# A change to a kernel

A Trainium2 kernel in raw Bass. Each change is traced through the code before it is run; then its result is given, and at the end why.

## The inputs

From the reference program:

~~~python
D_MODEL = 1024
BATCH = 1
SEQ = 512
DEPTH = 2
DEC_BATCH = 8
DEC_SEQ = 1
PAST_LEN = 256
PAGE_SIZE = 128
N_A = DEPTH // 2
N_B = DEPTH - N_A
HEAD_DIM = 64
N_HEADS = D_MODEL // (2 * HEAD_DIM)
QK_DIM = N_HEADS * 2 * HEAD_DIM
V_DIM = N_HEADS * 2 * HEAD_DIM
D_FF = ((8 * D_MODEL // 3 + 255) // 256) * 256
CONV_WIDTH = 31
ROPE_THETA = 10000.0
Q_BLOCK = 128
EPS = 1e-6
LAMBDA_STD = 0.1
kernel_name = "yoco_conformer_diffattn_step"
_drawn_inputs = setup_inputs
def setup_inputs(seed: int = 0) -> dict:
    key = jax.random.key(seed)
    ks = jax.random.split(key, 32)
    n_pages = PAST_LEN // PAGE_SIZE
    n_pool = (DEC_BATCH * n_pages * 5) // 4
    f32 = jnp.float32
    nrm = lambda k, shape, s: jax.random.normal(k, shape, f32) * s
    gain = lambda k, shape: 1.0 + 0.02 * jax.random.normal(k, shape, f32)
    page_table = jax.random.permutation(ks[5], n_pool)[:DEC_BATCH * n_pages]
    page_table = page_table.reshape(DEC_BATCH, n_pages).astype(jnp.int32)
    return {
        "x_prompt": nrm(ks[0], (BATCH, SEQ, D_MODEL), 1.0),
        "x_sample": nrm(ks[1], (DEC_BATCH, DEC_SEQ, D_MODEL), 1.0),
        "state_conv": nrm(ks[2], (N_A, DEC_BATCH, CONV_WIDTH - 1, D_MODEL), 0.5),
        "cache_k": nrm(ks[3], (n_pool, PAGE_SIZE, N_HEADS, 2 * HEAD_DIM), 1.0),
        "cache_v": nrm(ks[4], (n_pool, PAGE_SIZE, N_HEADS, 2 * HEAD_DIM), 1.0),
        "page_table": page_table,
        "norm_ffn": gain(ks[6], (DEPTH, 2, D_MODEL)),
        "ffn_w_in": nrm(ks[7], (DEPTH, 2, D_MODEL, 2 * D_FF), D_MODEL ** -0.5),
        "ffn_w_out": nrm(ks[8], (DEPTH, 2, D_FF, D_MODEL), D_FF ** -0.5),
        "norm_mix": gain(ks[9], (DEPTH, D_MODEL)),
        "conv_w_in": nrm(ks[10], (N_A, D_MODEL, 2 * D_MODEL), D_MODEL ** -0.5),
        "conv_b_in": nrm(ks[11], (N_A, 2 * D_MODEL), 0.02),
        "conv_dw": nrm(ks[12], (N_A, CONV_WIDTH, D_MODEL), CONV_WIDTH ** -0.5),
        "conv_dw_b": nrm(ks[13], (N_A, D_MODEL), 0.02),
        "conv_ln_g": gain(ks[14], (N_A, D_MODEL)),
        "conv_ln_b": nrm(ks[15], (N_A, D_MODEL), 0.02),
        "conv_w_out": nrm(ks[16], (N_A, D_MODEL, D_MODEL), D_MODEL ** -0.5),
        "conv_b_out": nrm(ks[17], (N_A, D_MODEL), 0.02),
        "kv_norm": gain(ks[18], (D_MODEL,)),
        "w_kv": nrm(ks[19], (D_MODEL, QK_DIM + V_DIM), D_MODEL ** -0.5),
        "w_q": nrm(ks[20], (N_B, D_MODEL, QK_DIM), D_MODEL ** -0.5),
        "lambda_q1": nrm(ks[21], (N_B, HEAD_DIM), LAMBDA_STD),
        "lambda_k1": nrm(ks[22], (N_B, HEAD_DIM), LAMBDA_STD),
        "lambda_q2": nrm(ks[23], (N_B, HEAD_DIM), LAMBDA_STD),
        "lambda_k2": nrm(ks[24], (N_B, HEAD_DIM), LAMBDA_STD),
        "subln_g": gain(ks[25], (N_B, 2 * HEAD_DIM)),
        "w_o": nrm(ks[26], (N_B, V_DIM, D_MODEL), V_DIM ** -0.5),
        "norm_final": gain(ks[27], (D_MODEL,)),
    }
def setup_inputs(seed=0):
    import zlib
    import numpy as np
    out = dict(_drawn_inputs(seed))
    spreads = {}
    factors = {'norm_ffn': 3.76,
     'norm_mix': 2.667,
     'conv_b_in': 2.754,
     'conv_ln_g': 3.259,
     'conv_ln_b': 2.867,
     'kv_norm': 2.906,
     'lambda_q1': 4.077,
     'lambda_k1': 6.874,
     'subln_g': 41.346,
     'norm_final': 9.702,
     'conv_b_out': 5.392}
    for name, (base, spread) in spreads.items():
        noise = np.random.default_rng([zlib.crc32(name.encode()), seed]).standard_normal(out[name].shape)
        drawn = base * np.exp(spread * noise) if base else spread * noise
        out[name] = __import__('jax').numpy.asarray(drawn.astype(out[name].dtype))
    for name, factor in factors.items():
        out[name] = (out[name] * factor).astype(out[name].dtype)
    return out
~~~

## The kernel

This version passes the check below. Parts that the changes do not touch are left out, as marked.

~~~python
import math
from contextlib import ExitStack
import numpy as np
import concourse.bass as bass
from concourse import mybir
from concourse.alu_op_type import AluOpType as ALU
F32 = mybir.dt.float32
F32R = mybir.dt.float32r
BF16 = mybir.dt.bfloat16
I32 = mybir.dt.int32
ACT = mybir.ActivationFunctionType
AX = mybir.AxisListType
P = 128
D = 1024
KD = D // P
SEQ = 512
NS = 8
T = SEQ + NS
# ... lines 19 to 21 left out
HEADS = 8
HD = 64
# ... lines 24 to 33 left out
NEG = -1.0e30
# ... lines 35 to 40 left out
NVEC = _at
C_ID, C_ROT, C_MASK, C_PAIR, C_EVEN, C_ODD = 0, P, 2 * P, 3 * P, 3 * P + HD, 3 * P + HD + 1
NCST = C_ODD + 1
# ... lines 44 to 50 left out
def plan(w_in, w_out, c_in, c_out, w_kv, w_q, w_o):
# ... lines 52 to 57 left out
    def square(w):
        v = w.rearrange("(k p) (m c) -> p m k c", p=P, c=P)
        return lambda g, c: v[:, 4 * g + c, :, :]
# ... lines 61 to 63 left out
    phases = (ffn(0) + [Phase("conv_in", KD, 2 * KD, 1, pair(c_in[0], 1)), Phase("conv_out", KD, KD, 1, square(c_out[0]))]
              + ffn(1) + [Phase("k", KD, KD, 1, square(w_kv[:, 0:D])), Phase("v", KD, KD, 1, square(w_kv[:, D:2 * D]))]
              + ffn(2) + [Phase("q", KD, KD, 1, square(w_q[0])), Phase("o", KD, KD, 1, square(w_o[0]))] + ffn(3))
    chunk = unit = pairs = h = sets = 0
    for ph in phases:
        ph.chunk0, ph.unit0, ph.pair0, ph.h0 = chunk, unit, pairs, h
        chunk += ph.chunks
# ... lines 71 to 73 left out
        if ph.kind in ("up", "conv_in", "k", "q"):
# ... lines 75 to 78 left out
    for a, b in zip(phases, phases[1:]):
        a.next = b
    return phases
def trunk(nc, xT, vec_d, cst_d, rope_d, lam_d, stateT, state, cache_k, cache_v, pages, w_in, w_out, c_in, c_out,
          w_kv, w_q, w_o, y_d, conv_d, new_state_d, k_d, v_d, vs_d):
    q_dram = nc.dram_tensor("q_dram", (NS, D), F32, kind="Internal").ap()
    phases = plan(w_in, w_out, c_in, c_out, w_kv, w_q, w_o)
    KIND = {}
    for ph in phases:
        KIND.setdefault(ph.kind, []).append(ph)
    last_phase = phases[-1]
    with ExitStack() as ctx:
        def sb(name, shape, dt=F32):
            return ctx.enter_context(nc.sbuf_tensor(name, shape, dt))
        def sem(name):
            return ctx.enter_context(nc.semaphore(name))
        cursor = [-(-nc.sbuf_base // 32) * 32]
        top = cursor[0]
        def place(name, shape, dt=F32, at=None):
            size = int(np.prod(shape[1:])) * (2 if dt == BF16 else 4)
            if at is None:
# ... lines 100 to 113 left out
        acc = place("acc", [P, T])
        sq = place("sq", [P, 2, T])
# ... lines 116 to 118 left out
        vec = place("vec", [P, NVEC])
        cst = place("cst", [P, NCST])
        ones_d = place("ones_d", [P, P])
        ident_b = place("ident_b", [P, P], BF16)
        mask_b = place("mask_b", [P, P], BF16)
# ... lines 124 to 142 left out
        def over(base, size, items):
            made, at = [], base
            for name, shape in items:
                made.append(place(name, shape, at=at))
                at = where[name][1]
            assert at <= base + size, (items, at - base - size)
            return made
# ... lines 150 to 187 left out
        squared = sem("squared")
        sq_used = sem("sq_used")
        acc_copied = sem("acc_copied")
        summed = sem("summed")
        mean_done = sem("mean_done")
        var_done = sem("var_done")
        var_read = sem("var_read")
        inv_made = sem("inv_made")
        spread_done = sem("spread_done")
        rstd_made = sem("rstd_made")
        inputs = sem("inputs")
        in_state = sem("in_state")
        in_rope = [sem("in_rope_k"), sem("in_rope_q")]
        const_done = sem("const_done")
        lam_step = sem("lam_step")
        rot_done = sem("rot_done")
        cos_done = sem("cos_done")
        sin_done = sem("sin_done")
        rope_done = sem("rope_done")
        v_turned = sem("v_turned")
        v_copied = sem("v_copied")
        vs_copied = sem("vs_copied")
        kv_out = sem("kv_out")
        out_done = sem("out_done")
        glu_done = sem("glu_done")
        tap_made = sem("tap_made")
        tap_added = sem("tap_added")
        tapped = sem("tapped")
        diag_made = sem("diag_made")
        pe_tapped = sem("pe_tapped")
        joined = sem("joined")
        conv_done = sem("conv_done")
        centred = sem("centred")
        ln_scaled = sem("ln_scaled")
# ... lines 222 to 228 stand in the diff
        qb_full = [sem(f"qb_full{s}") for s in range(2)]
        v_page_used = sem("v_page_used")
        scores_done = sem("scores_done")
        max_done = sem("max_done")
        exp_done = sem("exp_done")
        a_done = sem("a_done")
        aT_done = sem("aT_done")
        aT_copied = sem("aT_copied")
        o_done = sem("o_done")
# ... lines 238 to 240 left out
        o_hi_made = sem("o_hi_made")
        o_lo_made = sem("o_lo_made")
        kprod_done = sem("kprod_done")
        kred_done = sem("kred_done")
        d_new, d_scores, d_max, d_exp, d_weights = (sem(n) for n in ("d_new", "d_scores", "d_max", "d_exp", "d_weights"))
        d_turned, d_turned_read, d_out, d_squared, d_stat, d_normed = (
            sem(n) for n in ("d_turned", "d_turned_read", "d_out", "d_squared", "d_stat", "d_normed"))
        d_inv, d_spread = sem("d_inv"), sem("d_spread")
        d_cleared, d_av_copied, d_av_turned = sem("d_cleared"), sem("d_av_copied"), sem("d_av_turned")
# ... lines 250 to 256 stand in the diff
        def groups(engine, ph, body, first=False, last=False):
            a, b = int(first), ph.groups - int(last)
            if ph.groups <= 2:
                a = b = ph.groups
                for g in range(a):
                    body(g)
                return
            if first:
                body(0)
# ... lines 266 to 269 left out
        def wait_then_address(engine, semaphore, value):
            engine.wait_ge(semaphore, value)
            if not isinstance(value, int):
                engine.wait_ge(inputs, N_IN)
        def coming(ph, g, c):
            if c < 2:
                return ph, g, c + 2
            if isinstance(g, int) and g == ph.groups - 1:
                return (ph.next, 0, c - 2) if ph.next else None
            return ph, g + 1, c - 2
        def col(name, i):
            at = VEC[name] + i
            return vec[:, at:at + 1] if isinstance(at, int) else vec[:, bass.ds(at, 1)]
        def at(tensor, m):
            return tensor[:, m, :] if isinstance(m, int) else tensor[:, bass.ds(m, 1), :].rearrange("p a t -> p (a t)")
# ... lines 285 to 288 left out
        SUMS_BEFORE = {("down", 0): KD, ("conv_out", 0): 2 * KD, ("down", 1): 3 * KD, ("down", 2): 4 * KD,
# ... lines 290 to 294 left out
        STEPS = HEADS * (SEQ // P)
# ... lines 296 to 298 left out
        def shares(m):
            return LAST_TAPS if isinstance(m, int) and m == KD - 1 else (DVE_TAPS, POOL_TAPS, PE_TAPS)
        def diagonal(m, i):
            return diag[:, (m + i // PE_TAPS) % 2 if isinstance(m, int) else m, i % PE_TAPS, :]
        def fresh(ph):
            return ph.kind in ("up", "conv_in", "k", "q") and not (ph.kind == "up" and ph.j == 2)
        @block.sync
        def _(sp):
            def load_chunk(ph, g, c):
                n = ph.chunk0 + 4 * g + c
                if not (isinstance(n, int) and n < 4):
                    wait_then_address(sp, weights_ready, n - 3)
                dst = raw[:, c, 0:ph.tiles * P].rearrange("p (k c) -> p k c", c=P)
                sp.dma_start(dst, ph.weights(g, c)).then_inc(raw_full[c], 16)
            def page_of(i, cache):
                pg = sp.value_load(pages_s[0:1, i:i + 1], min_val=0, max_val=NPOOL - 1)
                return cache[bass.ds(pg, 1), :, :].rearrange("a t f -> (a t) f")
            def load_page(i):
                if i >= len(K_SLOTS):
                    sp.wait_ge(kprod_done, i - len(K_SLOTS) + 1)
                s = i % len(K_SLOTS)
                sp.dma_start(K_SLOTS[s], page_of(i, cache_k)).then_inc(k_page_full[s], 16)
            def load_q(b):
                if b >= 2:
                    sp.wait_ge(kprod_done, NPG * (b - 1))
                sp.dma_start(qb[:, b % 2, :], q_dram[b:b + 1, :].broadcast_to([P, D])).then_inc(qb_full[b % 2], 16)
            def load_v_page(i):
                if i == 0:
                    sp.wait_ge(kprod_done, NS * NPG)
                if i >= len(V_SLOTS):
                    sp.wait_ge(v_page_used, i - len(V_SLOTS) + 1)
# ... lines 330 to 339 stand in the diff
            sp.dma_start(lam_row[0:1, :, :], lam_d).then_inc(inputs, 16)
            sp.dma_start(pages_s[0:1, :], pages).then_inc(inputs, 16)
            load_chunk(first_chunk, 0, 2)
            load_chunk(first_chunk, 0, 3)
            for ph in phases:
                if ph.kind == "o":
                    for c in range(4):
                        load_chunk(ph, 0, c)
                    sp.wait_ge(chunk_used, ph.chunk0)
                    sp.wait_ge(rope_done, 2 * KD)
                    for i in range(NS * NPG):
                        load_page(i)
                        if i == 1:
                            sp.wait_ge(q_stored, 16)
# ... lines 354 to 358 left out
                        load_chunk(ph, 1, c)
                elif ph.kind == "conv_in":
                    for g in range(ph.groups):
                        for c in range(4):
                            load_chunk(ph, g, c)
                else:
                    groups(sp, ph, lambda g: [load_chunk(ph, g, c) for c in range(4)
                                              if not (ph is first_chunk and isinstance(g, int))], first=ph is first_chunk)
            sp.wait_ge(kv_out, N_KV_OUT)
# ... lines 368 to 374 stand in the diff
                slot = c % 2 if ph.per == 1 else c // 2
                pe.wait_ge(weights_ready, n + 1)
                if part == 0 and not (isinstance(u, int) and u < 2):
# ... lines 378 to 385 stand in the diff
                    elif ph.kind == "conv_out":
                        hi, lo, need = h_hi[:, MIX + kk], h_lo[:, MIX + kk], (h_ready, ph.h0 - KD + kk + 1)
                    elif ph.kind == "o":
                        hi, lo, need = h_hi[:, MIX + kk], h_lo[:, MIX + kk], (o_lo_made, HEADS + 1)
                    else:
                        hi, lo, need = xg_hi[:, kk], xg_lo[:, kk], (xg_ready, KD * ph.set + kk + 1)
                    if opening:
                        pe.wait_ge(*need)
                    for i, (w, m) in enumerate(((w_hi, hi), (w_hi, lo), (w_lo, hi))):
                        for s in range(2):
                            mm = nc.tensor.matmul(unit[slot][:, s, :], w[:, c % 2, k * P:(k + 1) * P],
                                                  m[:, s * HALF:(s + 1) * HALF], start=kk == 0 and i == 0,
                                                  stop=kk == ph.per * ph.tiles - 1 and i == 2)
                mm.then_inc(chunk_used, 1)
            def mean(m, src, out):
                for s in range(2):
                    mm = nc.tensor.matmul(out[:, s, :], ones_d[:, :], src[:, s * HALF:(s + 1) * HALF],
# ... lines 403 to 418 left out
            def layer_norm(made):
                tap_products(KD - 1)
                for m in range(KD - 3, KD):
                    mm = conv_mean(m)
                mm.then_inc(mean_done, 1)
                pe.wait_ge(rstd_made, made)
                for m in range(KD):
                    pe.wait_ge(squared, 2 * KD + m + 1)
                    mean(m, sq[:, m % 2, :], ps_stat).then_inc(sq_used, 1)
                pe.wait_ge(acc_copied, 1)
                for i, b in enumerate(BLOCKS):
                    mm = nc.tensor.matmul(ps_all[:, 6, i:i + 1], acc[:, b:b + P], cst[:, C_ID:C_ID + 1], start=True, stop=True)
# ... lines 431 to 436 stand in the diff
                for i, b in enumerate(BLOCKS):
                    mm = nc.tensor.matmul(ps_var[:, i:i + 1], acc[:, b:b + P], ones_d[:, 0:1], start=True, stop=True)
                mm.then_inc(var_done, 1)
            def spread(made):
                pe.wait_ge(inv_made, made)
                for i, b in enumerate(BLOCKS):
                    half, at_b = divmod(b, HALF)
                    mm = nc.tensor.matmul(ps_stat[:, half, at_b:at_b + P], inv[:, i:i + 1].broadcast_to([P, P]),
                                          cst[:, C_ID:C_ID + P], start=True, stop=True)
                mm.then_inc(spread_done, 1)
            def rotate(r, u):
# ... lines 448 to 450 left out
                for s in range(2):
                    mm = nc.tensor.matmul(ps_rot[:, s, :], cst[:, C_ROT:C_ROT + P],
                                          t_gate[:, r % 2, s * HALF:(s + 1) * HALF], start=True, stop=True)
                mm.then_inc(rot_done, 1)
            def turn_v(m):
# ... lines 456 to 460 left out
                for t in range(SEQ // P):
                    mm = nc.tensor.transpose(ps_all[:, 6, t * P:(t + 1) * P], t_gate[:, m % 2, t * P:(t + 1) * P],
                                             cst[:, C_ID:C_ID + P])
                mm.then_inc(v_turned, 1)
            def scores(s):
# ... lines 466 to 469 left out
                for c in range(2):
                    rows = slice(c * HD, (c + 1) * HD)
                    nc.tensor.matmul(ps_all[:, 2 * (s % 2) + c, 0:keys], qT[rows, h, t * P:(t + 1) * P],
                                     kT[rows, h, 0:keys], start=True, stop=False)
                for c in range(2):
                    mm = nc.tensor.matmul(ps_all[:, 2 * (s % 2) + c, keys - P:keys], ident_b[:, :], mask_b[:, :],
                                          start=False, stop=True)
                mm.then_inc(scores_done, 1)
            def turn_a(s):
                pe.wait_ge(a_done, s + 1)
                if s >= 2:
                    pe.wait_ge(aT_copied, s - 1)
                for k in range(s % (SEQ // P) + 1):
                    mm = nc.tensor.transpose(ps_all[:, 4 + s % 2, k * P:(k + 1) * P],
                                             at_n[:, s % 2, k * P:(k + 1) * P], cst[:, C_ID:C_ID + P])
                mm.then_inc(aT_done, 1)
# ... lines 486 to 495 left out
            def head_stat(h):
# ... lines 497 to 499 left out
                for t in range(SEQ // P):
                    mm = nc.tensor.matmul(ps_all[:, 7, t:t + 1], sq[:, 0, t * P:(t + 1) * P], ones_d[:, 0:1], start=True, stop=True)
                mm.then_inc(o_stat, 1)
            def head_spread(h):
                pe.wait_ge(o_inv, h + 1)
                for t in range(SEQ // P):
                    mm = nc.tensor.matmul(ps_all[:, 7, t * P:(t + 1) * P], inv[:, t:t + 1].broadcast_to([P, P]),
                                          cst[:, C_ID:C_ID + P], start=True, stop=True)
                mm.then_inc(o_spread, 1)
            def turn_q():
                for h in range(HEADS):
                    mm = nc.tensor.transpose(ps_all[0:NS, 4 + h // 4, h % 4 * P:(h % 4 + 1) * P], qT[:, h, SEQ:T],
                                             cst[:, C_ID:C_ID + P])
                mm.then_inc(q_turned, 1)
            def sample_scores():
# ... lines 515 to 517 left out
                for g in range(NPG):
                    nc.tensor.transpose(ps_all[:, 7, g * P:(g + 1) * P], s_dec[:, g].rearrange("p b j -> p (b j)"),
                                        cst[:, C_ID:C_ID + P])
                nc.tensor.matmul(ps_all[:, 7, PAST:PAST + 1], z_dec[:, :, :, :].rearrange("p b h c -> p (b h c)"),
                                 ones_d[:, 0:1], start=True, stop=True).then_inc(d_scores, 1)
            def turn_samples():
                pe.wait_ge(o_normed, TURN_AT // 4)
                pe.wait_ge(d_weights, 1)
                for g in range(NPG):
                    nc.tensor.matmul(ps_all[:, 7, g * HD:(g + 1) * HD], p_dec[:, g * P:(g + 1) * P],
                                     cst[:, C_PAIR:C_PAIR + HD], start=True, stop=True)
                nc.tensor.matmul(ps_all[:, 7, 2 * HD:3 * HD], p_dec[:, PAST:PAST + 1].broadcast_to([P, P]),
                                 cst[:, C_PAIR:C_PAIR + HD], start=True, stop=True).then_inc(d_turned, 1)
            def sample_values(i):
                b, g = divmod(i, NPG)
                weights = at_dec[:, g].rearrange("p b c -> p (b c)")[:, b * HD:(b + 1) * HD]
                pe.wait_ge(v_page_full[i % len(V_SLOTS)], 16 * (i // len(V_SLOTS) + 1))
                for c in range(2):
                    mm = nc.tensor.matmul(ps_all[0:HD, 2 + c, :], weights, V_SLOTS[i % len(V_SLOTS)][:, c * SEQ:(c + 1) * SEQ],
                                          start=i == 0, stop=i == NS * NPG - 1)
                mm.then_inc(v_page_used, 1)
            def attention():
                pe.wait_ge(rope_done, 2 * KD)
                turn_q()
                pe.wait_ge(drained, Q0 + KD)
                pe.wait_ge(in_kt, 16)
                pe.wait_ge(const_done, 4)
                scores(0)
                scores(1)
                pe.wait_ge(q_copied, 1)
# ... lines 548 to 559 stand in the diff
                            pe.wait_ge(d_exp, 1)
                        if s == TURN_AT + 2:
                            pe.wait_ge(d_turned_read, 1)
                        head_stat(h)
                    if t == 1 and 0 <= h < HEADS:
                        head_spread(h)
                    if s == SCORES_AT:
                        sample_scores()
                    if s == TURN_AT:
                        turn_samples()
                    if s >= STEPS:
                        for i in range(*((0, 6), (6, 10), (10, NS * NPG))[s - STEPS]):
                            sample_values(i)
                pe.wait_ge(d_av_copied, 2)
                for h in range(HEADS):
                    mm = nc.tensor.matmul(ps_all[:, 0, h * NS:(h + 1) * NS], av[:, h * P:(h + 1) * P],
                                          cst[0:HD, C_ID + h:C_ID + HD:HEADS], start=True, stop=True)
                mm.then_inc(d_av_turned, 1)
                pe.wait_ge(d_squared, 1)
                nc.tensor.matmul(ps_all[0:HD, 3, 0:1], dec_sq[:, :], ones_d[:, 0:1], start=True, stop=True
                                 ).then_inc(d_stat, 1)
# ... lines 581 to 587 stand in the diff
                if fresh(ph):
                    sums += KD
# ... lines 590 to 601 stand in the diff
                        elif ph.kind == "q":
                            rotate(KD + r, Q0 + r)
                        elif ph.kind == "v" and r >= 0:
                            turn_v(r)
                        if ph.kind == "conv_in" and c % 2:
                            m = 2 * g + c // 2
                            if m >= 1:
                                tap_products(m - 1)
                            if m >= 3:
                                conv_mean(m - 3)
# ... lines 612 to 616 left out
                made += fresh(ph)
                if ph is phases[0]:
# ... lines 619 to 628 left out
                elif ph.kind == "conv_in":
                    layer_norm(made)
                    made += 1
            variance(sums + KD, (rstd_made, made))
            spread(made + 1)
        @block.scalar
        def _(act):
            squares = [0]
            def round_hi(ph, g, c):
                n = ph.chunk0 + 4 * g + c
                act.wait_ge(raw_full[c], 16 * (ph.chunk0 // 4 + g + 1))
                if not (isinstance(n, int) and n < 2):
                    act.wait_ge(chunk_used, n - 1)
                w = ph.tiles * P
                nc.scalar.activation(w_hi[:, c % 2, 0:w], raw[:, c, 0:w], ACT.Copy).then_inc(hi_made, 1)
            def ahead(ph, g, c):
                to = coming(ph, g, c)
                if to:
# ... lines 647 to 665 stand in the diff
            nc.scalar.activation(lam_s[0:1, 2:4], lam_s[0:1, 0:2], ACT.Exp).then_inc(lam_step, 1)
            act.dma_start(new_state_d, state[:, 1:CW - 1, :]).then_inc(out_done, 16)
            def up(ph):
                def body(g):
                    for q in range(2):
                        u, p = ph.unit0 + 4 * g + 2 * q, ph.pair0 + 2 * g + q
                        ahead(ph, g, 2 * q)
                        act.wait_ge(drained, u + 1)
                        nc.scalar.activation(t_act[:, q, :], t_gate[:, q, :], ACT.Silu).then_inc(act_done, 1)
                        ahead(ph, g, 2 * q + 1)
                        wait_then_address(act, drained, u + 2)
                        if isinstance(g, int) and g == 0 and q == 0 and ph.j in (1, 2):
# ... lines 678 to 681 left out
                        nc.scalar.activation(at(h_hi, 2 * g + q), t_out[:, q, :], ACT.Copy).then_inc(h_hi_made, 1)
                groups(act, ph, body, first=True, last=True)
            def residual(ph):
                key = (ph.kind, ph.j)
                sums = SUMS_BEFORE[key]
                def body(g):
                    for c in range(4):
                        ahead(ph, g, c)
                        if c % ph.per == ph.per - 1:
                            m = (4 * g + c) if ph.per == 1 else 2 * g + c // 2
                            act.wait_ge(summed, sums + m - 1)
                            wait_then_address(act, drained, ph.unit0 + m + 1)
                            if SET_AFTER[key] is not None:
                                nc.scalar.activation(at(xg_hi, m), at(x, m), ACT.Copy, scale=gain(SET_AFTER[key], m)
                                                     ).then_inc(xg_hi_made, 1)
                            slot = (c if ph.per == 1 else c // 2) % 2
                            nc.scalar.activation(sq[:, slot, :], at(x, m), ACT.Square).then_inc(squared, 1)
                groups(act, ph, body, last=True)
            def conv_in(ph):
# ... lines 701 to 704 left out
                def diagonals(m, slot, first, count):
                    v, p, _ = shares(m)
                    for i in range(first, first + count):
                        nc.scalar.activation(diagonal(slot, i), cst[:, C_ID:C_ID + P], ACT.Copy,
                                             scale=col("dw", KD * (v + p + i) + m)).then_inc(diag_made, 1)
                def body(g):
                    for q in range(2):
                        m = 2 * g + q
                        following = None if isinstance(m, int) and m == KD - 1 else (g + q, 1 - q)
                        v, count, n = shares(m)
                        act.wait_ge(glu_done, m + 1)
                        for i in range(count):
                            if following and i == MID_HI:
                                ahead(ph, following[0], 2 * following[1])
                            if following and i == MID_GATE:
                                sigmoid(*following)
                                ahead(ph, following[0], 2 * following[1] + 1)
                                if not (isinstance(m, int) and m == 0):
# ... lines 723 to 730 left out
                            elif not (isinstance(m, int) and m == 0):
                                last = POOL_TAPS - 1 - (POOL_TAPS - 1 - i) % 3
                                wait_then_address(act, tap_added, (POOL_TAPS - 1) * (m - 1) + last)
                            nc.scalar.activation(tap[:, i % 3, :], glu[:, q, j:j + SEQ], ACT.Copy,
# ... lines 735 to 740 left out
                act.wait_ge(summed, 2 * KD)
                for m in range(KD):
# ... lines 743 to 745 left out
                    nc.scalar.activation(sq[:, m % 2, :], conv[:, m, :], ACT.Square).then_inc(squared, 1)
                act.dma_start(conv_d, tail[:, :, :]).then_inc(out_done, 16)
                for m in range(KD):
# ... lines 749 to 752 left out
                    nc.scalar.activation(h_hi[:, MIX + m, :], t_act[:, m % 2, :], ACT.Copy).then_inc(h_hi_made, 1)
# ... lines 754 to 765 left out
            def store_v(m):
                act.wait_ge(v_turned, m + 1)
                nc.scalar.activation(v_tok[:, m, :], ps_all[:, 6, :], ACT.Copy).then_inc(v_copied, 1)
# ... lines 769 to 783 left out
            def attention():
# ... lines 785 to 795 left out
                nc.scalar.activation(kprod[0:NS, :].rearrange("p (a c) -> p a c", a=2), ps_all[0:NS, 4:6, :], ACT.Copy
# ... lines 797 to 800 left out
                for s in range(STEPS + 5):
                    if s + 1 < STEPS:
                        exps(s + 1)
                    if s < STEPS:
                        keys = (s % 4 + 1) * P
                        act.wait_ge(aT_done, s + 1)
                        nc.scalar.activation(aT[:, s % 2, 0:keys], ps_all[:, 4 + s % 2, 0:keys], ACT.Copy
# ... lines 808 to 813 left out
                    if t == 0 and 0 <= h < HEADS:
                        act.wait_ge(o_normed, h + 1)
                        nc.scalar.activation(h_hi[:, MIX + h, 0:SEQ], sq[:, 1, 0:SEQ], ACT.Copy, scale=sub_g[:, 0:1]
                                             ).then_inc(o_hi_made, 1)
                    h, t = divmod(s - 4, 4)
                    if t == 0 and 0 <= h < HEADS:
                        act.wait_ge(o_done, h + 1)
                        nc.scalar.activation(acc[:, 0:SEQ], ps_all[:, 6, :], ACT.Copy)
                        nc.scalar.activation(sq[:, 0, 0:SEQ], ps_all[:, 6, :], ACT.Square).then_inc(o_squared, 1)
                act.wait_ge(v_page_used, NS * NPG)
                nc.scalar.activation(av[:, SEQ:D], ps_all[0:HD, 3, :], ACT.Copy).then_inc(d_av_copied, 1)
                act.wait_ge(d_out, 2)
                nc.scalar.activation(dec_sq[:, :], dec_o[:, :], ACT.Square).then_inc(d_squared, 1)
                act.wait_ge(d_normed, 1)
                nc.scalar.activation(h_hi[:, MIX:KF, SEQ:T], dec_n[:, :].rearrange("p (h b) -> p h b", h=HEADS),
                                     ACT.Copy, scale=sub_g[:, 0:1]).then_inc(o_hi_made, 1)
            for ph in phases:
# ... lines 831 to 846 left out
        def _(dve):
# ... lines 848 to 852 left out
            made = [0]
# ... lines 854 to 864 left out
                dve.wait_ge(xg_hi_made, KD * s + m + 1)
                nc.vector.scalar_tensor_tensor(at(xg_lo, m), at(x, m), gain(s, m), at(xg_hi, m), ALU.mult, ALU.subtract
                                               ).then_inc(xg_ready, 1)
            def rms(squares=ps_var):
                made[0] += 1
                dve.wait_ge(var_done, made[0])
                nc.vector.tensor_scalar(var[:, :], squares, EPS, None, ALU.add).then_inc(var_read, 1)
                dve.wait_ge(spread_done, made[0])
                nc.vector.tensor_copy(halves(rstd[:, :]), ps_stat).then_inc(rstd_made, 1)
# ... lines 874 to 884 stand in the diff
            nc.vector.tensor_reduce(lam_s[0:1, 0:2], lam_prod[0:1, :, :], AX.X, ALU.add).then_inc(lam_step, 1)
            dve.wait_ge(lam_step, 3)
            nc.vector.tensor_scalar(lam_s[0:1, 4:5], lam_s[0:1, 3:4], lam_s[0:1, 2:3], LAM_INIT, ALU.subtract, ALU.subtract
                                    ).then_inc(lam_step, 1)
            nc.vector.tensor_scalar(sub_g[:, :], col("sub", 0), 1.0 - LAM_INIT, None, ALU.mult)
            def spread_lambda():
                dve.wait_ge(lam_step, 5)
                link(nc.vector.tensor_scalar(neglam[:, :], ps_all[:, 6, 0:1], float(D), None, ALU.mult))
                nc.vector.scalar_tensor_tensor(pairco[:, :], cst[:, C_ODD:C_ODD + 1], neglam[:, :], cst[:, C_EVEN:C_EVEN + 1],
                                               ALU.mult, ALU.add)
# ... lines 895 to 907 left out
            def residual(ph):
                s = SET_AFTER[ph.kind, ph.j]
                def body(g):
                    for c in range(4):
# ... lines 912 to 915 left out
                        if last:
                            op, by = {"down": (ALU.mult, 0.5), "o": (ALU.mult, 1.0)}.get(ph.kind) or (ALU.add, col("b_out", m))
                            xm = halves(at(x, m))
                            nc.vector.scalar_tensor_tensor(xm, unit[slot], by, xm, op, ALU.add).then_inc(drained, 1)
                        ahead(ph, g, c)
                        if last and s is not None:
                            x_lo(s, m)
                groups(dve, ph, body, last=True)
            def taps(m, q, between):
                chains = (conv[:, m, 0:SEQ] if isinstance(m, int) else conv[:, bass.ds(m, 1), 0:SEQ].rearrange("p a t -> p (a t)"),
                          conv_b[:, :])
                for j in range(shares(m)[0]):
                    if j == MID_DVE:
                        between()
                    src = glu[:, q, j:j + SEQ]
                    w = col("dw", KD * j + m)
                    out = chains[j % 2]
                    if j == 0:
                        i = nc.vector.tensor_scalar(out, src, w, col("dw_b", m), ALU.mult, ALU.add)
                    elif j == 1:
                        i = nc.vector.tensor_scalar(out, src, w, None, ALU.mult)
                    else:
                        dve.wait_ge(tapped, DVE_TAPS * m + j - 1)
                        i = nc.vector.scalar_tensor_tensor(out, src, w, out, ALU.mult, ALU.add)
                    i.then_inc(tapped, 1)
                return chains
            def finish(m, q):
                a = conv[:, m, 0:SEQ] if isinstance(m, int) else conv[:, bass.ds(m, 1), 0:SEQ].rearrange("p a t -> p (a t)")
                dve.wait_ge(pe_tapped, m + 1)
                nc.vector.tensor_tensor(a, a, ps_all[:, 4 + q, :], ALU.add).then_inc(joined, 1)
                dve.wait_ge(joined, m + 1)
                dve.wait_ge(tap_added, (POOL_TAPS - 1) * m + shares(m)[1] - 1)
                nc.vector.tensor_tensor(a, a, conv_p[:, q, :], ALU.add).then_inc(conv_done, 1)
            def conv_in(ph):
# ... lines 950 to 955 left out
                def body(g):
                    for q in range(2):
                        n, m, p = ph.chunk0 + 4 * g + 2 * q, 2 * g + q, ph.pair0 + 2 * g + q
                        following = None if isinstance(m, int) and m == KD - 1 else (g + q, 1 - q)
# ... lines 960 to 963 left out
                        nc.vector.scalar_tensor_tensor(glu[:, q, CW - 1:CW - 1 + T], t_out[:, q, :], col("b_in", m), t_act[:, q, :],
                                                       ALU.add, ALU.mult).then_inc(glu_done, 1)
# ... lines 966 to 969 left out
                        win = window[:, m] if isinstance(m, int) else window[:, bass.ds(m, 1)].rearrange("p a j b -> p (a j) b")
                        nc.vector.tensor_copy(win[:, CW - 1, :], glu[:, q, CW - 1 + SEQ:CW - 1 + T]).then_inc(win_done, 2)
                        dve.wait_ge(win_done, 4 * m + 2)
                        w = vec[:, VEC["dw"] + m:VEC["dw"] + m + KD * (CW - 1) + 1:KD] if isinstance(m, int) else \
                            vec[:, bass.ds(VEC["dw"] + m, CW, KD)]
# ... lines 975 to 978 left out
                        nc.vector.tensor_tensor(a, a, b, ALU.add)
                        cs = conv[:, m, SEQ:T] if isinstance(m, int) else conv[:, bass.ds(m, 1), SEQ:T].rearrange("p a t -> p (a t)")
                        nc.vector.tensor_reduce(cs, swin[:, :, :].rearrange("p j b -> p b j"), AX.X, ALU.add).then_inc(win_done, 1)
                        dve.wait_ge(win_done, 4 * m + 4)
                        nc.vector.tensor_scalar(cs, cs, col("dw_b", m), None, ALU.add)
                        if not (isinstance(m, int) and m == 0):
# ... lines 985 to 994 left out
                nc.vector.tensor_copy(halves(acc[:, :]), ps_stat).then_inc(acc_copied, 1)
# ... lines 996 to 1041 left out
            def attention():
# ... lines 1043 to 1047 left out
                def combine(s):
# ... lines 1049 to 1055 left out
                    nc.vector.scalar_tensor_tensor(at_n[:, e, 0:keys], pr[:, e, 0, 0:keys], rl[:, e, 0:1], pr[:, e, 1, 0:keys],
                                                   ALU.mult, ALU.add).then_inc(a_done, 1)
                def own_scores():
                    nc.vector.memset(z_dec[:, :, :, :], 0.0).then_inc(d_new, 1)
                    dve.wait_ge(d_new, 1)
                    for c in range(2):
                        rows = slice(c * HD, (c + 1) * HD)
# ... lines 1063 to 1084 left out
                for s in range(STEPS + 6):
                    if s < STEPS:
                        combine(s)
                    if s + 2 < STEPS:
                        maxima(s + 2)
                    h, t = divmod(s - 6, 4)
                    if t == 0 and 0 <= h < HEADS:
                        dve.wait_ge(o_stat, h + 1)
                        nc.vector.tensor_scalar(var[:, 0:SEQ // P], ps_all[:, 7, 0:SEQ // P], D / P, EPS, ALU.mult, ALU.add).then_inc(o_var, 1)
                    if t == 1 and 0 <= h < HEADS:
                        dve.wait_ge(o_spread, h + 1)
                        nc.vector.tensor_tensor(sq[:, 1, 0:SEQ], ps_all[:, 7, :], acc[:, 0:SEQ], ALU.mult).then_inc(o_normed, 1)
                    h, t = divmod(s - 9, 4)
                    if t == 0 and 0 <= h < HEADS:
                        dve.wait_ge(o_hi_made, h + 1)
                        nc.vector.scalar_tensor_tensor(h_lo[:, MIX + h, 0:SEQ], sq[:, 1, 0:SEQ], sub_g[:, 0:1], h_hi[:, MIX + h, 0:SEQ],
# ... lines 1101 to 1109 left out
                    if 4 <= s < 4 + NS * NPG:
                        b, g = divmod(s - 4, NPG)
                        dve.wait_ge(kprod_done, s - 3)
                        nc.vector.tensor_reduce(s_dec[:, g, b, :], kprod[:, :].rearrange("p (j d) -> p j d", d=HD), AX.X,
                                                ALU.add).then_inc(kred_done, 1)
# ... lines 1115 to 1118 left out
                nc.vector.tensor_tensor(dec_o[:, :], ps_all[:, 0, 0:HD], own[:, :], ALU.add).then_inc(d_out, 1)
                dve.wait_ge(d_stat, 1)
                nc.vector.tensor_scalar(var[0:HD, 0:1], ps_all[0:HD, 3, 0:1], D / P, EPS, ALU.mult, ALU.add).then_inc(d_inv, 1)
# ... lines 1122 to 1126 left out
            for ph in phases:
                if fresh(ph):
                    rms()
                if ph.kind == "up":
                    up(ph)
                    if ph is phases[0]:
# ... lines 1133 to 1138 left out
                        attention()
                elif ph.kind == "v":
                    v(ph)
                else:
                    residual(ph)
            rms()
            for m in range(KD):
                nc.vector.scalar_tensor_tensor(x[:, m, :], x[:, m, :], col("final", m), rstd[:, :], ALU.mult, ALU.mult
                                               ).then_inc(final_done, 1)
        @block.gpsimd
# ... lines 1149 to 1155 stand in the diff
                else:
                    pool.wait_ge(summed, sums[0])
                    i = nc.gpsimd.tensor_tensor(acc[:, :], acc[:, :], src, ALU.add)
                i.then_inc(summed, 1)
                sums[0] += 1
            def add_squares():
                for m in range(KD):
                    squares[0] += 1
                    pool.wait_ge(squared, squares[0])
                    add_tile(m, sq[:, m % 2, :])
# ... lines 1166 to 1186 left out
            def conv_in(ph):
                for m in range(KD):
                    if m >= 2:
                        pool.wait_ge(conv_done, m - 1)
                    for i in range(1, shares(m)[1]):
                        pool.wait_ge(tap_made, POOL_TAPS * m + i + 1)
                        if i == 1:
                            s = nc.gpsimd.tensor_tensor(conv_p[:, m % 2, :], tap[:, 0, :], tap[:, 1, :], ALU.add)
                        else:
                            pool.wait_ge(tap_added, (POOL_TAPS - 1) * m + i - 1)
                            s = nc.gpsimd.tensor_tensor(conv_p[:, m % 2, :], conv_p[:, m % 2, :], tap[:, i % 3, :], ALU.add)
                        s.then_inc(tap_added, 1)
                squares[0] += KD
                rms()
            def rotary(ph):
                r0, u0 = (0, K0) if ph.kind == "k" else (KD, Q0)
                cs, out = (cs_k, k_new) if ph.kind == "k" else (cs_q, qT)
                def both(r):
                    pool.wait_ge(sin_done, r + 1)
                    pool.wait_ge(cos_done, r + 1)
                    nc.gpsimd.tensor_tensor(out[:, r - r0, :], t_act[:, r % 2, :], t_out[:, r % 2, :], ALU.add
# ... lines 1208 to 1232 left out
                pool.wait_ge(kred_done, NS * NPG)
                nc.gpsimd.memset(at_dec[:, :, :, :], 0.0).then_inc(d_cleared, 1)
                for h in range(NS * NPG // 4, HEADS):
                    head_power(h)
                pool.wait_ge(d_inv, 1)
                power(1, HD).then_inc(d_inv, 1)
            def power(n, rows=P):
                return nc.gpsimd.tensor_tensor(inv[0:rows, 0:n], var[0:rows, 0:n], minus_half[0:rows, 0:n], ALU.pow)
            made = [0]
            def rms():
# ... lines 1243 to 1249 stand in the diff
                    rms()
                if ph.kind == "up":
                    up(ph)
                elif ph.kind == "conv_in":
                    conv_in(ph)
                elif ph.kind in ("k", "q"):
                    rotary(ph)
                    if ph.kind == "q":
                        attention()
# ... lines 1259 to 1262 left out
                else:
                    add_squares()
            rms()
def kernel(**inputs):
    import concourse.bacc as bacc
    from concourse.bass_utils import run_bass_kernel_spmd
    a = {k: np.ascontiguousarray(v) for k, v in inputs.items()}
# ... lines 1270 to 1277 left out
    cst = np.concatenate([np.eye(P, dtype=f32), rot, np.where(i[None, :] > i[:, None], NEG, 0.0).astype(f32),
# ... lines 1279 to 1285 left out
    ins = {
        "xT": features(np.concatenate([a["x_prompt"].reshape(SEQ, D), a["x_sample"].reshape(NS, D)])),
        "vec": np.ascontiguousarray(rows.T),
        "cst": np.ascontiguousarray(cst),
# ... lines 1290 to 1314 left out
~~~

## The check

Each version is built for the chip and then run in the instruction-level simulator with its race detector on. The run must end, and the outputs must be finite and agree with the reference within bounds. A version can fail by a data race, a semaphore race, a deadlock, NaN or inf, wrong values, a read of memory that it has not written, or a refusal by the build. The simulator fills memory that was never written with NaN and refuses most reads of bytes that still belong to an earlier tile. The race detector takes semaphore waits and drains, with what follows from them, as order. Queue order serves between TensorE's matmuls and transposes, except in the row-tile case below; on another engine it does not order a compute instruction's write after an earlier compute instruction's read, whatever the distance. It also counts as data races, when nothing orders them, two engines on one PSUM bank and 32-partition quadrant, reads included; two matmuls from different row tiles of one tiling mode into one bank and quadrant; and two Pool instructions in which different Q7 cores both read or both write the same 16 partitions, the cores being counted from each operand's start partition. A wait on an engine's compute instruction covers its earlier compute instructions. Most reads of SBUF or PSUM bytes last written under another tensor's name are refused, padding included.

## Change 1, to the kernel above

~~~diff
--- before.py
+++ after.py
@@ -222,7 +222,8 @@
         ln_done = sem("ln_done")
         dve_self = sem("dve_self")
         in_kt, in_vt = sem("in_kt"), sem("in_vt")
-        x_in = [sem(f"x_in{i}") for i in range(2)]
+        vec_in = sem("vec_in")
+        x_in = [sem(f"x_in{i}") for i in range(4)]
         k_page_full = [sem(f"k_page_full{s}") for s in range(5)]
         v_page_full = [sem(f"v_page_full{s}") for s in range(6)]
         q_turned, q_copied, q_stored = sem("q_turned"), sem("q_copied"), sem("q_stored")
@@ -250,7 +251,7 @@
         glu_pad = sem("glu_pad")
         win_done = sem("win_done")
         final_done = sem("final_done")
-        N_IN = 16 * 4
+        N_IN = 16 * 3
         N_KV_OUT = 16 * (2 * KD + 1)
         N_OUT = 16 * (KD + 2)
         block = ctx.enter_context(nc.Block())
@@ -330,10 +331,10 @@
                 s = i % len(V_SLOTS)
                 sp.dma_start(V_SLOTS[s], page_of(i, cache_v)).then_inc(v_page_full[s], 16)
             first_chunk = phases[0]
-            sp.dma_start(vec[:, :], vec_d).then_inc(inputs, 16)
+            sp.dma_start(vec[:, :], vec_d).then_inc(vec_in, 16)
             load_chunk(first_chunk, 0, 0)
-            for i in range(2):
-                k = slice(i * KD // 2, (i + 1) * KD // 2)
+            for i in range(len(x_in)):
+                k = slice(i * KD // len(x_in), (i + 1) * KD // len(x_in))
                 sp.dma_start(x[:, k, :], xT[:, k, :]).then_inc(x_in[i], 16)
             load_chunk(first_chunk, 0, 1)
             sp.dma_start(cst[:, :], cst_d).then_inc(inputs, 16)
@@ -368,7 +369,7 @@
             sp.wait_ge(out_done, N_OUT)
         @block.tensor
         def _(pe):
-            def chunk(ph, g, c, made=None):
+            def chunk(ph, g, c, between=()):
                 n = ph.chunk0 + 4 * g + c
                 u = ph.unit0 + (4 * g + c if ph.per == 1 else 2 * g + c // 2)
                 part = c % ph.per
@@ -378,8 +379,8 @@
                     pe.wait_ge(drained, u - 1)
                 opening = isinstance(g, int) and g == 0 and c < ph.per and ph.kind != "v"
                 for k in range(ph.tiles):
-                    if made and k == 2:
-                        spread(made)
+                    if k in between:
+                        between[k]()
                     kk = part * ph.tiles + k
                     if ph.kind == "down":
                         hi, lo, need = h_hi[:, kk], h_lo[:, kk], (h_ready, ph.h0 - KF + kk + 1)
@@ -431,6 +432,9 @@
                 mm.then_inc(var_done, 1)
                 spread(made + 1)
             def variance(sums, free):
+                if not free:
+                    pe.wait_ge(inputs, N_IN)
+                    pe.wait_ge(const_done, 2)
                 pe.wait_ge(summed, sums)
                 if free:
                     pe.wait_ge(*free)
@@ -548,12 +552,12 @@
                 for s in range(STEPS + 3):
                     if s + 2 < STEPS:
                         scores(s + 2)
+                    if s < STEPS:
+                        turn_a(s)
                     if 1 <= s <= STEPS:
                         if s == 1:
                             pe.wait_ge(in_vt, 16)
                         values(s - 1)
-                    if s < STEPS:
-                        turn_a(s)
                     h, t = divmod(s - 5, 4)
                     if t == 0 and 0 <= h < HEADS:
                         if s == SCORES_AT + 2:
@@ -581,7 +585,6 @@
                 pe.wait_ge(d_inv, 2)
                 nc.tensor.matmul(ps_all[:, 3, 0:HD], inv[0:HD, 0:1].broadcast_to([HD, P]), cst[0:HD, C_ID:C_ID + HD],
                                  start=True, stop=True).then_inc(d_spread, 1)
-            pe.wait_ge(inputs, N_IN)
             sums = 0
             made = 0
             for ph in phases:
@@ -590,12 +593,14 @@
                 def body(g):
                     for c in range(4):
                         opening = isinstance(g, int) and g == 0
-                        chunk(ph, g, c, made + 1 if opening and c == 1 and fresh(ph) else None)
+                        if ph is phases[0] and opening and c == 1:
+                            chunk(ph, g, c, {3: lambda: variance(sums, None)})
+                            spread(made + 1)
+                        else:
+                            chunk(ph, g, c, {2: lambda: spread(made + 1)} if opening and c == 1 and fresh(ph) else ())
                         r = 4 * g + c - 1
                         if opening and c == 0:
-                            if ph is phases[0]:
-                                pe.wait_ge(const_done, 2)
-                            if fresh(ph):
+                            if fresh(ph) and ph is not phases[0]:
                                 variance(sums, (rstd_made, made) if made else None)
                         elif ph.kind == "k":
                             rotate(r, K0 + r)
@@ -647,19 +652,19 @@
                     round_hi(*to)
             def x_hi(s, m):
                 nc.scalar.activation(xg_hi[:, m, :], x[:, m, :], ACT.Copy, scale=gain(s, m)).then_inc(xg_hi_made, 1)
-            def square(sums, m, src):
-                if not (isinstance(sums + m, int) and sums + m < 2):
-                    act.wait_ge(summed, sums + m - 1)
-                nc.scalar.activation(sq[:, m % 2, :], src, ACT.Square).then_inc(squared, 1)
-            act.wait_ge(inputs, N_IN)
+            act.wait_ge(vec_in, 16)
             round_hi(phases[0], 0, 0)
             for m in range(KD):
-                if m % (KD // 2) == 0:
-                    act.wait_ge(x_in[m // (KD // 2)], 16)
+                if m % 2 == 0:
+                    act.wait_ge(x_in[m // 2], 16)
                 x_hi(0, m)
             round_hi(phases[0], 0, 1)
-            for m in range(KD):
-                square(0, m, x[:, m, :])
+            nc.scalar.activation(acc[:, :], x[:, 0, :], ACT.Square).then_inc(squared, 1)
+            for m in range(1, KD):
+                if m >= 3:
+                    act.wait_ge(summed, m - 1)
+                nc.scalar.activation(sq[:, m % 2, :], x[:, m, :], ACT.Square).then_inc(squared, 1)
+            act.wait_ge(inputs, N_IN)
             nc.scalar.activation(ident_b[:, :], cst[:, C_ID:C_ID + P], ACT.Copy).then_inc(const_done, 1)
             nc.scalar.activation(mask_b[:, :], cst[:, C_MASK:C_MASK + P], ACT.Copy).then_inc(const_done, 1)
             act.wait_ge(lam_step, 2)
@@ -874,11 +879,17 @@
                 dve.wait_ge(rstd_made, made[0])
             def scaled(out, slot):
                 return nc.vector.tensor_tensor(halves(out), unit[slot], halves(rstd[:, :]), ALU.mult)
-            dve.wait_ge(inputs, N_IN)
+            dve.wait_ge(vec_in, 16)
             split_lo(phases[0], 0, 0)
             for m in range(KD):
                 x_lo(0, m)
             split_lo(phases[0], 0, 1)
+            for m in range(1, KD):
+                dve.wait_ge(squared, m + 1)
+                if m >= 2:
+                    dve.wait_ge(summed, m)
+                nc.vector.tensor_tensor(acc[:, :], acc[:, :], sq[:, m % 2, :], ALU.add).then_inc(summed, 2 if m == 1 else 1)
+            dve.wait_ge(inputs, N_IN)
             nc.vector.tensor_tensor(lam_prod[0:1, :, :], lam_row[0:1, 0:4:2, :], lam_row[0:1, 1:4:2, :], ALU.mult
                                     ).then_inc(lam_step, 1)
             dve.wait_ge(lam_step, 1)
@@ -1149,7 +1160,7 @@
         def _(pool):
             nc.gpsimd.memset(ones_d[:, :], 1.0 / D).then_inc(const_done, 1)
             nc.gpsimd.memset(minus_half[:, :], -0.5).then_inc(const_done, 1)
-            sums, squares = [0], [0]
+            sums, squares = [KD], [KD]
             def add_tile(m, src):
                 if m == 0:
                     i = nc.gpsimd.tensor_copy(acc[:, :], src)
@@ -1243,7 +1254,6 @@
                 made[0] += 1
                 pool.wait_ge(var_read, made[0])
                 power(len(BLOCKS)).then_inc(inv_made, 1)
-            add_squares()
             for ph in phases:
                 load_for(ph)
                 if fresh(ph):
~~~

### Trace

**Step 1. Hunks in order.**
- `vec_in` is added; `x_in` goes from 2 to 4 semaphores.
- `N_IN` goes from 64 to 48.
- SP: the vec load increments `vec_in`; x is loaded in four pieces of two tiles.
- PE `chunk`: `between` is now a map from k to a call.
- PE `variance`: with no `free` it first waits `inputs` 48 and `const_done` 2.
- PE attention: `turn_a(s)` (banks 4/5) now precedes `values(s-1)`.
- PE: the opening `inputs` wait is gone.
- PE phase 0: variance moves into chunk 1 at k=3, and spread moves after chunk 1.
- ACT: waits `vec_in`; square 0 goes into `acc`, squares 1 to 7 into `sq`; the `inputs` wait comes later.
- DVE: waits `vec_in`, adds squares into `acc`, increments `summed`.
- Pool: counters start at KD, and the opening `add_squares()` is removed.

**Step 2. Input counts.** `inputs` is raised by cst, lam_row and pages, 3 × 16 = 48. No intermediate value is awaited. `vec_in` receives 16 once. Piece i of x covers tiles 2i and 2i+1; i=3 gives 6 and 7. ACT waits `x_in[m // 2]` at m = 0, 2, 4, 6, before reading each pair. DVE reads x only after `xg_hi_made`, which follows ACT's wait. Vec is covered by `vec_in` on both engines. The counts agree.

**Step 3. `summed`, run by hand.** DVE m=1 waits `squared` 2, which covers ACT's write of `acc` and of sq[1]; `summed` becomes 2. DVE m=2 waits `squared` 3 and `summed` 2, then gives 3. A middle trip, m=4, waits `summed` 4 and gives 5. The last, m=7, waits 7 and gives 8. ACT m=1 and m=2 write sq[1] and sq[0] for the first time, because square 0 went to `acc`. ACT m=3 rewrites sq[1] after `summed` 2, when DVE m=1 has read it. ACT m=7 waits 6, which is DVE m=5. Every reuse is guarded, and PE's wait for 8 meets KD.

**Step 4. Does Pool collide with those increments later?** Its first `add_tile` waits `squared` 9. That square follows ACT's `drained` wait in the down phase. That drain depends on PE units issued after the variance, and it is a DVE instruction later than all seven adds. So PE's read of `acc`, DVE's writes and DVE's increments all come before Pool's copy. Pool then brings `summed` to 9, where the old numbering had it.

**Step 5. Startup cycles.** ACT does round_hi 0, x_hi 0 to 7, round_hi 1, then squares that need DVE's adds. DVE does split_lo 0, x_lo, split_lo 1, then adds that need ACT's squares one ahead. PE chunk 0 needs only these. In chunk 1 at k=3 PE waits `summed` 8, which needs nothing from PE. Spread then waits `inv_made`, which comes through DVE `var_read` and Pool's power. No cycle appears in the printed waits.

**Step 6. Variance inside an open accumulation group.** At k=3 the group of unit[1] is open. A start matmul clears written-bits over its own bank and quadrants. Whether `ps_var` shares a bank with unit[1] is decided by lines left out, so nothing is concluded. The lambdas are called immediately, so `sums` = 8 and `made` = 0 hold.

**Step 7. The attention swap.** ACT writes `aT[:, s % 2]` after `aT_done` s+1. Does that still cover the last reader, values(s-2)? For s=2, values(0) is issued in PE trip 1 and turn_a(2) in trip 2, and matmuls complete in program order. It does. Is there a new cycle? In trip s, turn_a(s) needs combine(s), which needs exps(s); ACT issues that in trip s-1 before waiting `aT_done` s. values(s-1) needs `aT_copied` s, from ACT trip s-1. At s = 4h+4 ACT waits `o_done` h+1 only after its copy for s, and PE reaches values(4h+3) right after turn_a(4h+4). DVE's `o_stat` wait is in trip 4h+6, while PE gives it in 4h+5. At s=0 only turn_a runs; at s=STEPS only values runs. `in_vt` still precedes values(0). The swap holds on the printed lines.

**Step 8. Waits that left with Pool's `add_squares()`.** `const_done` has four increments: Pool's memsets of `ones_d` and `minus_half`, then ACT's `ident_b` and `mask_b`. PE's `pe.wait_ge(const_done, 2)` is meant to mean that both memsets landed, since variance reads `ones_d`. What keeps ACT's two increments from supplying that 2?

Before the change, ACT's `square` waited on `summed` from m=2, and Pool produced `summed` after its memsets. So ACT's increments came after Pool's two. Values 1 and 2 could be only Pool's.

Now ACT's waits up to `ident_b` are `vec_in`, `raw_full`, `x_in`, `summed` and `inputs`. The DMAs are SP's, and none of their printed issues waits on Pool. `summed` now comes from DVE, whose printed waits are `vec_in`, `xg_hi_made`, `squared` and `summed`. The split_lo body is left out; chunks 0 and 1 depend on ACT's `hi_made` as far as can be seen. No edge from Pool to ACT remains.

**Step 9. Does anything else order PE after the memsets?** PE before variance waits `weights_ready`, `xg_ready`, `inputs`, `const_done` and `summed`. Its earlier proof through Pool's `summed` is also gone. If ACT's copies complete before either memset, `const_done` reaches 2 and PE reads `ones_d` unwritten. In ordinary timing the memsets start at once and ACT waits for DMAs, about 2 µs each by the Trainium skill's DMA page, so values should still be right. The order rests on time alone: one wait can be met by two different sets of increments, from engines that nothing orders. The later wait for 4 needs all four and is unambiguous.

**Step 10. `minus_half`.** Pool's power reads on each core the partitions that same core wrote, and it waits `var_read`, which follows PE's variance. In change 1 its proof passes through the same `const_done` wait, so it weakens too.

**Step 11. Weighing.** Arithmetic, slots and the swap hold. The fault is `const_done` ≥ 2, where ACT's increments lost their order after Pool's memsets. A detector working from semaphore order would be expected to report the wait before any value goes wrong. The underlying data race on `ones_d` ranks second. The forecast is a semaphore race. The remaining doubt is whether a left-out line orders ACT after Pool, or the detector credits the increments that actually arrived.

Verdict before the run: it fails with a semaphore race (chance of passing: 27 in 100).

### Result

The version failed with a semaphore race.

~~~text
SemaphoreRace: Activation (I-9040) increments semaphore 128:const_done from 2 to 3 and is not ordered after PE (I-1228)'s wait for it >= 2, which can be met by Pool (I-13291) (incremented it to 1), Pool (I-13292) (incremented it to 2) and also by Pool (I-13291) (incremented it to 1) and this update: on hardware the wait may pass after either.
~~~

## Trying a fix

Step 8 found this fault: I-13291 and I-13292 are Pool's memsets, I-9040 an ACT copy raising `const_done` to 3, and I-1228 PE's wait for 2. ACT must follow Pool's two increments. Waiting before `ident_b` supplies that, and keeps the variance in chunk 1.

~~~diff
--- before.py
+++ after.py
@@ -666,4 +666,5 @@
                 nc.scalar.activation(sq[:, m % 2, :], x[:, m, :], ACT.Square).then_inc(squared, 1)
             act.wait_ge(inputs, N_IN)
+            act.wait_ge(const_done, 2)
             nc.scalar.activation(ident_b[:, :], cst[:, C_ID:C_ID + P], ACT.Copy).then_inc(const_done, 1)
             nc.scalar.activation(mask_b[:, :], cst[:, C_MASK:C_MASK + P], ACT.Copy).then_inc(const_done, 1)
~~~

ACT's own increments stand behind its new wait, so only Pool's memsets can meet it. Both ACT increments then follow the two that PE counted. Pool's memsets open its queue and wait for nothing, so no cycle arises, and the count stays 4. What remains is a fault hidden by the first: the bank of `ps_var` inside the open group, left-out waits, or the attention swap. These look less likely than a pass. Chance of passing: 83 in 100.

The patched version passed the check.

The pass confirms that ACT's wait closes the semaphore race, and it bears out the forecast that the first fault hid no other that the check finds. It does not test the swap of `turn_a` alone, and the patched version was not run on a chip. The patch cures the fault and gives up only that ACT may run its copy into `ident_b`, and what follows in its queue, before the memsets land. "ACT must follow Pool's two increments" is too strong: a semaphore of their own for ACT's two copies would also do.

## Why change 1 failed

For a wait for at least a count, an increment that the wait did not count is safe when it is ordered after the wait, or after the increments that the wait counted. The rule comes from the message and the way the race detector judges such waits. Before the change, the old chain through Pool's `summed` supplied the second order. In change 1 ACT's two increments have neither order.

A chip is exposed too: the Trainium skill's architecture page says the engines synchronise only through semaphores. PE could read `ones_d` before it is written. Likely timing hides this, since the memsets start at once while ACT waits for DMAs; not run.

The trace in hindsight. The trace's verdict was right. Step 8 decided it, by asking which increments can make up the 2. The message names a mixed case, one Pool increment and one from ACT; step 9's example takes both from ACT, and the missing order is the same. Step 6 left the bank of `ps_var` open, and steps 5 and 8 rested partly on the unseen split_lo body. The patched version keeps the early variance, the DVE sums and the swap of `turn_a`, and as a whole it passes in the simulator. The race on `ones_d`, which step 11 ranked behind the reported one, is closed as well: PE's wait for 2 now proves both memsets.

To carry over. When a change moves work off an engine and deletes its increments, list for every semaphore with several producers which of them can now meet each wait below the full total, and find what orders the others after that wait or after the increments it is meant to count.
